# A change to a kernel

A Trainium2 kernel in raw Bass. Each change is traced through the code before it is run; then its result is given, and at the end why.

## The inputs

From the reference program:

~~~python
D_MODEL = 1024
BATCH = 1
SEQ = 1024
DEPTH = 1
DEC_BATCH = 8
DEC_SEQ = 8
PAST_LEN = 8192
PAGE_SIZE = 128
MIX_WIDTH = D_MODEL
WIDTH_A = MIX_WIDTH // 2
WIDTH_B = MIX_WIDTH - WIDTH_A
CHUNK = 128
HEADS_A = 8
HEAD_DIM_A = WIDTH_A // HEADS_A
POOL_WINDOWS = (2, 4, 8, 16)
POOL_GROUPS = len(POOL_WINDOWS)
POOL_GROUP_DIM = WIDTH_B // POOL_GROUPS
POOL_HIST = max(POOL_WINDOWS) - 1
PROJ_WIDTH = 2 * WIDTH_A + WIDTH_B
N_MEM = 256
X_HEADS = 4
X_HEAD_DIM = D_MODEL // X_HEADS
N_EXPERT_GROUPS = 4
EXPERTS_PER_GROUP = 4
N_EXPERTS = N_EXPERT_GROUPS * EXPERTS_PER_GROUP
TOP_K_INNER = 2
D_EXPERT = D_MODEL // 4
EPS = 1e-6
kernel_name = "hymba_gmlp_pool_hmoe_step"
~~~

## The kernel

This version passes the check below. Parts that the changes do not touch are left out, as marked.

~~~python
from contextlib import ExitStack
import numpy as np
import concourse.bass as bass
from concourse import mybir
F32 = mybir.dt.float32
I32 = mybir.dt.int32
BF16 = mybir.dt.bfloat16
F32R = mybir.dt.float32r
ALU = mybir.AluOpType
ACT = mybir.ActivationFunctionType
AX_X = mybir.AxisListType.X
ds = bass.ds
P = 128
D = 1024
KC = D // P
# ... lines 16 to 18 left out
NT = SEQ // P + 1
TS = NT - 1
WA = 512
HA, DHA = 8, 64
# ... lines 23 to 26 left out
MC = NM // P
XH, XD = 4, 256
DC = XD // P
EG, EE = 4, 4
NE = EG * EE
FE = 256
FC = FE // P
EPS = 1e-6
PAIRS = 2 * (SEQ + ROWS_S)
NTILE = (PAIRS + NE * (P - 1)) // P
MIN_TILES = -(-PAIRS // P)
NL2 = EG + NE
# ... lines 39 to 45 stand in the diff
NCST = 4 + NT + NTAB + NE + P + 2 * NT
WHOLE = 1.5 * 2 ** 23
KB = 1024
X_AT = 182 * KB + 768
# ... lines 50 to 87 left out
def bcast(ap, n):
    return ap.rearrange("p (a o) -> p a o", o=1).to_broadcast([ap.shape[0], ap.shape[1], n])
def bcast4(ap, n):
    return ap.rearrange("p a (b o) -> p a b o", o=1).to_broadcast([ap.shape[0], ap.shape[1], ap.shape[2], n])
def front_stage(nc, io, keep, base, x1_dram, kt_dram, vt_dram):
    sem = Sems(nc, keep["all"], "f")
    def at(n, s, kb, d=F32):
        return nc.alloc_sbuf_tensor_at("f_" + n, s, d, offset=base + int(kb * KB))
    ps, ident, nhalf, gcol = keep["ps"], keep["ident"], keep["nhalf"], keep["gcol"]
# ... lines 97 to 103 left out
    W = 160
# ... lines 105 to 114 left out
    junk, junkv = at("junk", [P, D], W + 52, BF16), at("junkv", [P, WA], W + 54, BF16)
    mixed = at("mixed", [P, WA], W + 55)
    bias = at("bias", [P, 2, HA], W + 57)
    st = at("st", [P, 24], W + 57.25)
# ... lines 119 to 126 left out
    c_ld, m_ld, wk0_ld, win_ld = sem("c_ld"), sem("m_ld", MC), sem("wk0_ld", 2), sem("win_ld", 3)
    rg_ld, x_ld, mix_ld, band_ld = sem("rg_ld", 2), sem("x_ld", 3), sem("mix_ld"), sem("band_ld")
    rhi_ok, rlo_ok, whi_ok, wlo_ok = (sem(n) for n in ("rhi_ok", "rlo_ok", "whi_ok", "wlo_ok"))
    const_ok, kv_ps, nat_ok, kT_ps, kT_ok = (sem(n) for n in ("const_ok", "kv_ps", "nat_ok", "kT_ps", "kT_ok"))
    k_st, v_st, kT_st, vT_ps, vT_ok = sem("k_st"), sem("v_st", 2), sem("kT_st"), sem("vT_ps"), sem("vT_ok")
    (sq_ok, r_ok, tr_ps, hTh_ok, hT_ok, v_ps, z_ps, u_ps, vg_ok, vsq_ok, vr_ok, v_ok, z_ok,
     u_ok, pool_ps, mix_ps, mixed_ok, poolT_ok, a_ok, y_ps, aT_ps, yh_ok, ah_ok, y_ok, aT_ok, out_ps, x1_ok) = (
        sem(n) for n in ("sq_ok", "r_ok", "tr_ps", "hTh_ok", "hT_ok", "v_ps", "z_ps",
                         "u_ps", "vg_ok", "vsq_ok", "vr_ok", "v_ok", "z_ok", "u_ok", "pool_ps", "mix_ps", "mixed_ok",
                         "poolT_ok", "a_ok", "y_ps", "aT_ps", "yh_ok", "ah_ok", "y_ok", "aT_ok", "out_ps", "x1_ok"))
    x1_st, cv_st, smp_st = sem("x1_st", 3), sem("cv_st"), sem("smp_st")
    WIN = (1, 2, 0)
    ORD = [TS] + list(range(TS))
# ... lines 140 to 143 left out
    def sp_program(sp, start_attention):
# ... lines 145 to 219 left out
    def pool_program(pool):
        pool.memset(ident[:, :], 0.0).then_inc(const_ok, 1)
        pool.memset(nhalf[:, :], -0.5).then_inc(const_ok, 1)
        pool.wait_ge(const_ok, 2)
        pool.affine_select(out=ident[:, :], in_=ident[:, :], compare_op=ALU.not_equal, fill=1.0, base=0,
                           pattern=[[-1, P]], channel_multiplier=1).then_inc(const_ok, 1)
        def rms(c, n, width, ok):
            pool.tensor_scalar(st[:, c + 1:c + 2], st[:, c:c + 1], 1.0 / width, EPS, ALU.mult, ALU.add).then_inc(ok, 1)
            pool.wait_ge(ok, 2 * n + 1)
            pool.tensor_tensor(st[:, c + 2:c + 3], st[:, c + 1:c + 2], nhalf[:, :], ALU.pow).then_inc(ok, 1)
        for m in range(MC):
            pool.wait_ge(sq_ok, m + 1)
            rms(4 * m, m, D, r_ok)
        def x_rms(s):
            pool.wait_ge(sq_ok, MC + s + 1)
            if s >= 2:
                pool.wait_ge(vg_ok, s - 1)
                pool.wait_ge(z_ok, s - 1)
                pool.wait_ge(u_ok, s - 1)
            rms(8 + 4 * (s % 2), MC + s, D, r_ok)
        x_rms(0)
        pool.wait_ge(mix_ld, 16 * 9)
        pool.affine_select(out=wsTs[:, :, :], in_=wsTs[:, :, :], compare_op=ALU.is_ge, fill=0.0, base=0,
                           pattern=[[0, HA], [1, ROWS_S]], channel_multiplier=-1).then_inc(const_ok, 1)
        pool.tensor_tensor(w_pool[:, :, :].rearrange("p g n -> p (g n)"), w_pool[:, :, :].rearrange("p g n -> p (g n)"),
                           mixed[:, :], ALU.mult).then_inc(const_ok, 1)
        pool.affine_select(out=wsT[:, :, :], in_=wsT[:, :, :], compare_op=ALU.is_ge, fill=0.0, base=0,
                           pattern=[[0, HA], [1, P]], channel_multiplier=-1).then_inc(const_ok, 1)
        for s in range(NT):
            if s + 1 < NT:
                x_rms(s + 1)
            pool.wait_ge(vsq_ok, s + 1)
            if s >= 1:
                pool.wait_ge(v_ok, s)
            rms(16, s, WA, vr_ok)
            if s == TS or s == 0:
                pool.wait_ge(v_ok, s + 1)
                dst = io["chunk_v_p"] if s else io["chunk_v_s"]
                pool.dma_start(dst, v[0:P if s else ROWS_S, :]).then_inc(cv_st, 16)
                pool.wait_ge(z_ok, s + 1)
                if s:
                    pool.dma_start(io["pool_p"], z[s % 2][P - HIST:P, :]).then_inc(smp_st, 16)
                else:
                    pool.dma_start(io["pool_s"][:, HIST - NL:HIST, :], z[0][0:ROWS_S, :]).then_inc(smp_st, 16)
    def act_program(act, start_attention):
# ... lines 265 to 293 left out
        def square(s):
            act.wait_ge(x_ld[s % 3], 16 * (s // 3 + 1))
            act.wait_ge(sq_ok, MC + s)
            if s >= 2:
                act.wait_ge(r_ok, 2 * (MC + s) - 2)
            act.activation(junk[:, :], xin[:, s % 3, :], ACT.Square,
                           accum_out=st[:, 8 + 4 * (s % 2):9 + 4 * (s % 2)]).then_inc(sq_ok, 1)
# ... lines 301 to 373 left out
    def dve_program(dve, start_attention):
# ... lines 375 to 460 left out
    def pe_program(pe, start_attention):
# ... lines 462 to 484 left out
        def turn(s):
            pe.wait_ge(x_ld[s % 3], 16 * (s // 3 + 1))
            pe.wait_ge(hT_ok, 2 * KC + s) if s else pe.wait_ge(kT_ok, MC)
            for c in range(KC):
                last = pe.transpose(ps[:, c // 4, c % 4 * P:(c % 4 + 1) * P], xin[:, s % 3, c * P:(c + 1) * P],
                                    ident[:, :])
            last.then_inc(tr_ps, 1)
# ... lines 492 to 537 left out
        def out(s):
            pe.wait_ge(aT_ok, s + 1)
            for h in range(2):
                if h == 0 and s >= 1:
                    pe.wait_ge(x1_ok, 2 * s - 1)
                if s == 0:
                    pe.wait_ge(rlo_ok, 4 * (5 + h))
                hi, lo = PLACE[4 + h][1:]
                last = split_product(pe, ps[:, 7 if h == 0 else 5, :],
                                     [((cTh[:, c, :], cTl[:, c, :]), (hi[:, c, :], lo[:, c, :])) for c in range(KC)])
                last.then_inc(out_ps, 1)
# ... lines 549 to 569 left out
        for s in range(NT + 1):
# ... lines 571 to 585 left out
            if s < NT:
# ... lines 587 to 591 left out
                if s >= 1:
                    pe.wait_ge(u_ok, s)
                project(s, 2, 2, u_ps)
            if s + 1 < NT:
                turn(s + 1)
# ... lines 597 to 603 stand in the diff
    F = keep["front"]
    sem = Sems(nc, keep["all"], "t")
    def at(n, s, kb, d=F32):
        return nc.alloc_sbuf_tensor_at("t_" + n, s, d, offset=base + int(kb * KB))
    X, ps, ident, nhalf = (keep[n] for n in ("x", "ps", "ident", "nhalf"))
# ... lines 609 to 623 left out
    VT = at("VT", [P, KC, NM], 210.75)
# ... lines 625 to 631 stand in the diff
    keep["attention_ld"] = [(q, 16 * 4) for q in kv_ld] + [(x_ld[0], 16 * 3), (x_ld[1], 16 * 4)]
    th_ps, hTh_ok, hT_ok, sq_ok, r_ok, zero_ok = (F[n] for n in ("tr_ps", "hTh_ok", "hT_ok", "sq_ok", "r_ok", "const_ok"))
    TH0, HT0 = MC + NT, 2 * KC + NT
    (hS_ok, qS_ps, qS_ok, qT_ps, qT_ok, fold_ps, fh_ok, fl_ok, ks_ps, max_ok, nb_ok, exp_ok, inv_ok,
     p_ok, tp_ps, pS_ok, pv_ps, oS_ok, oT_ps, oT_ok, outS_ps, sc_ps, pTh_ok, pT_ok, out_ps,
     x2_ok) = (sem(n) for n in (
# ... lines 638 to 677 left out
    def sp_program(sp):
        def load_x(t, which):
            sp.dma_start(X[:, t, :], x1_dram[t * P:(t + 1) * P, :]).then_inc(x_ld[which], 16)
# ... lines 681 to 690 left out
        for t in range(3, 7):
# ... lines 692 to 700 stand in the diff
        pool.memset(qT[:, :, :, :], 0.0).then_inc(zero_ok, 1)
        for n in range(NT):
            pool.wait_ge(sq_ok, TH0 + n + 1)
            pool.tensor_scalar(st[:, 4 * n + 1:4 * n + 2], st[:, 4 * n:4 * n + 1], 1.0 / D, EPS, ALU.mult,
                               ALU.add).then_inc(r_ok, 1)
            pool.wait_ge(r_ok, 2 * TH0 + 2 * n + 1)
            pool.tensor_tensor(st[:, 4 * n + 2:4 * n + 3], st[:, 4 * n + 1:4 * n + 2], nhalf[:, :],
                               ALU.pow).then_inc(r_ok, 1)
            if n == 0:
                pool.wait_ge(r_ok, 2 * TH0 + 2)
                pool.wait_ge(F["out_ps"], 2 * NT)
                for g in range(2):
                    rows = slice(g * ROWS_S, (g + 1) * ROWS_S)
# ... lines 714 to 726 stand in the diff
            act.wait_ge(fold_ps, k + 1)
            if k < KC:
                if k == 0:
                    act.wait_ge(zero_ok, 6 + 1)
                act.activation(WKh[:, k, :], wide(fold_bank(k)), ACT.Identity, scale=gxs[:, k:k + 1]).then_inc(fh_ok, 1)
            else:
                if k == KC + 4:
                    act.wait_ge(zero_ok, 6 + 4)
                act.copy(VWh[k - KC][:, :], wide(fold_bank(k))).then_inc(fh_ok, 1)
        def exps(k, bank, out, scale):
            act.wait_ge(nb_ok, k + 1)
            c = XH * (k % 3)
            for h in range(XH):
                last = act.activation(out[:, h * NM:(h + 1) * NM], wide(bank)[:, h * NM:(h + 1) * NM], ACT.Exp,
                                      bias=sm[:, 1, c + h:c + h + 1], scale=scale,
# ... lines 742 to 774 left out
        act.wait_ge(r_ok, 2 * TH0 + 4)
        exps(2, 2, E, st[:, 6:7])
        hi_hT(1)
        for t in range(TS + 1):
            if t >= 1:
                act.wait_ge(tp_ps, 2 + t)
                if t >= 2:
                    act.wait_ge(out_ps, 2 * (t - 1))
                act.copy(pTh[:, :, :], turned(4)).then_inc(pTh_ok, 1)
            if 1 <= t < TS:
                act.wait_ge(tp_ps, 2 + t)
                act.wait_ge(r_ok, 2 * TH0 + 2 * t + 4)
                exps(2 + t, 2, E, st[:, 4 * t + 6:4 * t + 7])
            if 1 <= t and t + 1 < TS:
# ... lines 789 to 801 stand in the diff
            if k < KC:
# ... lines 803 to 876 left out
        last.then_inc(x2_ok, 1)
        lo_hT(1)
        for t in range(TS + 1):
# ... lines 880 to 882 left out
            if 1 <= t < TS:
                maxima(2 + t, 2, (sc_ps, 2 * t + 2))
            if 1 <= t and t + 1 < TS:
# ... lines 886 to 905 stand in the diff
            pe.wait_ge(hT_ok, HT0)
            for c in range(KC):
                last = pe.transpose(ps[:, 0, c * ROWS_S:(c + 1) * ROWS_S], xS[0:ROWS_S, c * P:(c + 1) * P],
                                    ident[0:ROWS_S, 0:ROWS_S])
            last.then_inc(th_ps, 1)
        else:
            pe.wait_ge(hS_ok, 1)
            pe.wait_ge(wq_ld, 32)
            for c in range(KC):
                for g in range(2):
# ... lines 916 to 922 stand in the diff
                pe.wait_ge(F["x1_ok"], 2 * NT)
# ... lines 924 to 927 left out
            elif k == NF - 1:
                pe.wait_ge(hT_ok, HT0 + 1)
# ... lines 930 to 982 left out
        def turn(t):
            pe.wait_ge(x_ld[0 if t < 3 else 1 if t < 7 else 2], (48, 64, 16)[0 if t < 3 else 1 if t < 7 else 2])
            pe.wait_ge(hT_ok, HT0 + t) if t else pe.wait_ge(fl_ok, 14)
            for c in range(KC):
                last = pe.transpose(ps[:, c // 4, c % 4 * P:(c % 4 + 1) * P], X[:, t, c * P:(c + 1) * P], ident[:, :])
            last.then_inc(th_ps, 1)
        def scores(t, n):
            if n == 0:
                pe.wait_ge(hT_ok, HT0 + t + 1)
                pe.wait_ge(exp_ok, 2 + t) if t else pe.wait_ge(oT_ok, 1)
            split_product(pe, ps[:, 2 + n, :], [((hTh[t % 2][:, c, :], hTl[t % 2][:, c, :]), (WKh[:, c, n * 512:(n + 1) * 512],
                                                                               WKl[:, c, n * 512:(n + 1) * 512]))
                                                for c in range(KC)]).then_inc(sc_ps, 1)
# ... lines 996 to 1001 stand in the diff
        def out(t, n):
            pe.wait_ge(pT_ok, t + 1)
            if t:
                pe.wait_ge(x2_ok, 2 * t + n)
            elif n == 0:
                pe.wait_ge(x2_ok, 1)
            split_product(pe, ps[:, 6 + n, :], [((pTh[:, j, :], pTl[:, j, :]), (VWh[j][:, n * 512:(n + 1) * 512],
                                                                               VWl[j][:, n * 512:(n + 1) * 512]))
                                                for j in range(KC)]).then_inc(out_ps, 1)
# ... lines 1011 to 1044 left out
        last.then_inc(outS_ps, 1)
        pe.wait_ge(fl_ok, NF)
        turn(1)
        for t in range(TS):
            if t + 1 < TS:
                scores(t + 1, 0)
            turn_probs(t)
            if t + 1 < TS:
# ... lines 1053 to 1062 stand in the diff
        nonlocal top
        top -= -(-int(np.prod(shape[1:])) * 4 // 64) * 64
# ... lines 1065 to 1071 stand in the diff
    sb("tok", [P, NT])
    sb("pad", [P, 2])
# ... lines 1074 to 1080 stand in the diff
        sp.dma_start(dst, src).then_inc(keep["rc_ld"], 16)
    keep["routing_loads"] = len(consts)
def load_piece(sp, io, keep, n, p):
    at = n % RING * FC * D
    sp.dma_start(keep["raw"][p][:, at:at + FC * D], io["w_e"][n * P:(n + 1) * P, p * FC * D:(p + 1) * FC * D]).then_inc(
        keep["w_ld"][p], 16)
def routing_stage(nc, io, keep, base, h_dram, acc_dram):
    sem = Sems(nc, keep["all"], "r")
    X, ps, ident, nhalf, xs = (keep[n] for n in ("x", "ps", "ident", "nhalf", "xs"))
    WT, IDX, TAB, GATE = (keep[n] for n in ("wt", "idx", "tab", "gate"))
    A_ = keep["att"]
    K2 = 2 * NT
    NTHR = NT
# ... lines 1094 to 1101 stand in the diff
        size = int(np.prod(s[1:])) * (2 if d == BF16 else 4)
        t = nc.alloc_sbuf_tensor_at("r_" + n, s, d, offset=place[part])
# ... lines 1104 to 1114 stand in the diff
    HS = sb("c", "HS", [P, NT, EE])
    m = {n: sb("c", n, [P, NT]) for n in ("gmax", "gsum", "gp", "kg", "k1", "k2", "m1", "m2", "dm", "ex", "den", "rden")}
# ... lines 1117 to 1133 left out
    te, te2 = sb("b", "te", [P, NTAB, NE], BF16), nc.alloc_sbuf_tensor_at("r_te2", [P, NTAB, NE], F32, offset=base + 20 * KB)
    irow_b = sb("a", "irow_b", [P, P], BF16)
# ... lines 1136 to 1145 stand in the diff
    thr = cst[:, 4:4 + NTHR]
    c = 4 + NTHR
# ... lines 1148 to 1156 stand in the diff
            t = ORD[n]
            sp.wait_ge(A_["x2_ok"], 2 * n + 1)
            sp.dma_start(acc_dram[t * P:(t + 1) * P, :], X[:, t, :]).then_inc(keep["acc_st"], 16)
        for n in range(TS - 1):
            store(n)
        sp.wait_ge(A_["sc_ps"], 2 * TS)
        for n in range(RING):
            for p in (1, 2):
                if n:
                    sp.wait_ge(keep["w_ld"][p], 16 * n)
                load_piece(sp, io, keep, n, p)
        sp.wait_ge(A_["out_ps"], 2 * TS)
        for n in range(RING):
            if n:
                sp.wait_ge(keep["w_ld"][0], 16 * n)
            load_piece(sp, io, keep, n, 0)
        sp.wait_ge(xs_ok, NT)
        for n in range(TS - 1, NT):
# ... lines 1175 to 1239 stand in the diff
        act.wait_ge(A_ok, 1)
        act.activation(An[:, 1, :, :], A[:, :, :], ACT.Identity, scale=p1).then_inc(pA_ok, 1)
# ... lines 1242 to 1279 stand in the diff
        for n in range(NT):
            last = pe.matmul(ps[:, 6, (n + 1) * NE:(NT + 1) * NE].rearrange("p (t e) -> p t e", e=NE), ones_b[:, :],
                             Ms[:, n:n + 1, :].to_broadcast([P, NT - n, NE]), start=False, stop=(n == NT - 1))
        last.then_inc(cnt_ps, 1)
        pe.wait_ge(nA_ok, 1)
        pe.wait_ge(pA_ok, 1)
        for i in range(K2):
            pe.wait_ge(big_ok, i + 1)
            last = pe.matmul(ps[:, 7, 0:2 * NTILE].rearrange("p (a n) -> p a n", a=2), big_b[:, i, :], An[:, :, i, :],
                             start=(i == 0), stop=(i == K2 - 1))
        last.then_inc(idx_ps, 1)
    def pe_gates(pe):
        pe.wait_ge(G_ok, 1)
        for i in range(K2):
            last = pe.matmul(ps[:, 4, 0:3 * NTILE].rearrange("p (a n) -> p a n", a=3), big_b[:, i, :], G[:, :, i, :],
# ... lines 1295 to 1310 stand in the diff
            count[0] += 1
            ins.then_inc(step_ok, 1)
# ... lines 1313 to 1319 stand in the diff
        for i in range(2):
# ... lines 1321 to 1327 stand in the diff
            then(v(t4a[:, :, :], x, bcast(top, 4), ALU.is_equal))
            then(v(t4a[:, :, :], t4a[:, :, :], f4, ALU.mult))
# ... lines 1330 to 1332 left out
        v(d4[:, :, :], GL, bcast(m["gmax"][:, :], 4), ALU.subtract).then_inc(d_ok, 1)
# ... lines 1334 to 1405 left out
    def dve_tables(dve):
# ... lines 1407 to 1425 left out
        dve.wait_ge(gate_ps, 1)
        then(dve.tensor_copy(GATE[:, :], ps[:, 4, 0:NTILE]))
# ... lines 1428 to 1434 stand in the diff
        pe.matmul(out, xh, wl, start=False, stop=False)
        last = pe.matmul(out, xl, wh, start=False, stop=(n == len(pairs) - 1))
    return last
def experts_stage(nc, io, keep, h_dram, acc_dram):
    PIECE = FC * D
    assert 2 * PIECE == KC * 2 * FE
    sem = Sems(nc, keep["all"], "e")
    def at(n, s, kb, d=F32):
        return nc.alloc_sbuf_tensor_at("e_" + n, s, d, offset=keep["base"] + int(kb * KB))
    ps, ident, IDX, IDXR, IDXF, TAB, GATE, X, st = (
        keep[n] for n in ("ps", "ident", "idx", "idxr", "idxf", "tab", "gate", "x", "ast"))
    Wh, Wl, raw, w_ld = keep["Wh"], keep["Wl"], keep["raw"], keep["w_ld"]
    xTh, xTl = ([at(f"xT{n}{i}", [P, KC, P], 144 + 8 * i + (0 if n == "h" else 4), F32R) for i in range(2)] for n in "hl")
    xg, ring = keep["xg"], X[:, 0:4, :]
    aTh, aTl = (at(f"aT{n}", [P, FC, P], 176 if n == "h" else 177, F32R) for n in "hl")
    sg = at("sg", [P, FE], 178)
    nhalf = keep["nhalf"]
    done, gf = X[:, 4:4 + DONE, :], X[:, TS - 1, :]
    junk = at("junk", [P, D], 172, BF16)
    x_ld, a_ld, y_st, acc_st = sem("x_ld", XG), sem("a_ld"), sem("y_st"), keep["acc_st"]
# ... lines 1455 to 1461 stand in the diff
                         "y_ok"))
    turned = ps[:, 0:2, :].rearrange("p b (c t) -> p (b c) t", t=P)
# ... lines 1464 to 1469 left out
    def end(eng, e, row=3):
# ... lines 1471 to 1481 left out
    def sp_program(sp):
# ... lines 1483 to 1493 left out
    def pool_program(pool):
# ... lines 1495 to 1509 left out
        def scatter(j):
            pool.wait_ge(y_ok, 2 * j + 2)
            if j:
                pool.wait_ge(y_st, 16 * j)
# ... lines 1514 to 1521 stand in the diff
        def factors(j):
            c = 3 * (j % 2)
            pool.wait_ge(sq_ok, SQ0 + j + 1)
            pool.tensor_scalar(st[:, c + 1:c + 2], st[:, c:c + 1], 1.0 / D, EPS, ALU.mult, ALU.add).then_inc(r_ok, 1)
            pool.wait_ge(r_ok, 2 * SQ0 + 2 * j + 1)
            pool.tensor_tensor(st[:, c + 2:c + 3], st[:, c + 1:c + 2], nhalf[:, :], ALU.pow).then_inc(r_ok, 1)
        def finish(j, signal):
            pool.wait_ge(f_ok, j - EARLY + 1)
            if j > EARLY and signal is f_st:
                pool.wait_ge(f_st, 16 * (j - EARLY))
# ... lines 1532 to 1555 left out
    def act_program(act):
# ... lines 1557 to 1573 left out
        def square(j):
            act.wait_ge(y_ok, 2 * j + 2)
            act.wait_ge(sq_ok, SQ0 + j)
            if j >= EARLY + 2:
                act.wait_ge(f_ok, j - EARLY - 1)
            c = 3 * (j % 2)
            act.activation(junk[:, :], ring[:, j % 4, :], ACT.Square, accum_out=st[:, c:c + 1]).then_inc(sq_ok, 1)
# ... lines 1581 to 1600 left out
    def dve_program(dve, tables):
# ... lines 1602 to 1662 left out
    def pe_program(pe, gates):
        def turn(j, like):
            pe.wait_ge(x_ld[j % XG], 16 * (j // XG) + 16)
            if like >= 1:
                pe.wait_ge(xT_ok, j)
            for c in range(KC):
                last = pe.transpose(ps[:, c // 4, c % 4 * P:(c % 4 + 1) * P], xg[:, j % XG, c * P:(c + 1) * P],
                                    ident[:, :])
            last.then_inc(tr_ps, 1)
# ... lines 1672 to 1720 left out
def build(nc, io):
# ... lines 1722 to 1724 left out
    h_dram = nc.dram_tensor("h_rows", [NT * P, D], F32, kind="Internal").ap()
    acc_dram = nc.dram_tensor("acc_rows", [NT * P, D], F32, kind="Internal").ap()
    with ExitStack() as ctx:
        sb = lambda c, n, s, d=F32: c.enter_context(nc.sbuf_tensor(n, s, d))
        keep = {"all": ctx}
        keep["ps"] = ctx.enter_context(nc.psum_tensor("ps", [P, 8, 512], F32))
        keep["ident"] = sb(ctx, "ident", [P, P])
        keep["nhalf"] = sb(ctx, "nhalf", [P, 1])
        keep["gcol"] = sb(ctx, "gcol", [P, 4 * KC + NG])
        keep["ast"], keep["asm"], keep["gxs"] = sb(ctx, "ast", [P, 4 * NT]), sb(ctx, "asm", [P, 3, 3 * XH]), sb(ctx, "gxs", [P, KC])
        base = -(-nc.sbuf_base // 64) * 64
        x_at = base + X_AT
# ... lines 1737 to 1744 stand in the diff
        keep["idxr"] = nc.alloc_sbuf_tensor_at("idxr", [P, NTILE], I32, offset=x_at - 1216)
        keep["idxf"] = nc.alloc_sbuf_tensor_at("idxf", [P, NTILE], I32, offset=x_at - 1344)
        keep["tab"] = nc.alloc_sbuf_tensor_at("tab", [P, 5, NTAB], I32, offset=x_at - 1088)
        routing_buffers(nc, x_at - 1344, keep)
        keep["base"] = base
        for i, (n, d) in enumerate((("Wh", F32R), ("Wl", F32R), ("raw", F32))):
# ... lines 1751 to 1760 stand in the diff
        with nc.Block() as block:
            @block.sync
            def _(sp):
                front[0](sp, att[0][0])
                att[0][1](sp)
                route[0](sp)
                experts[0](sp)
# ... lines 1768 to 1775 stand in the diff
                front[2](act, att[2][0])
                att[2][1](act, route[2][0])
                route[2][1](act)
# ... lines 1779 to 1791 left out
def kernel(**inputs):
    import concourse.bacc as bacc
    from concourse.bass_utils import run_bass_kernel_spmd
    np_in = {k: np.asarray(v) for k, v in inputs.items()}
    nc = bacc.Bacc("TRN2", target_bir_lowering=False, num_devices=1, dynamic_dma_scratch_size=4096)
    arrays, io = {}, {}
    def give(name, a):
        a = np.ascontiguousarray(a)
        arrays["in_" + name] = a
        io[name] = nc.dram_tensor("in_" + name, a.shape, mybir.dt.from_np(a.dtype), kind="ExternalInput").ap()
# ... lines 1802 to 1811 left out
    gcol = np.concatenate([np_in[n].reshape(KC, P).T for n in ("g_mem", "g_mix", "g_xattn", "g_ffn")]
# ... lines 1813 to 1843 left out
    give("vc", vc.reshape(NB, P, 2 * D))
    give("g_ffn", np_in["g_ffn"])
    give("g_final", np_in["g_final"].reshape(1, D))
# ... lines 1847 to 1855 stand in the diff
    order = np.r_[TS, np.arange(TS)]
    give("cst", np.concatenate([np.arange(4, 0, -1), [-1], P * np.arange(1, NT), np.arange(NTAB),
                                np.diff(at, prepend=0), np.arange(P), np.tile(order, 2)]).astype(f)[None])
# ... lines 1859 to 1872 left out
        io[n] = nc.dram_tensor("out_" + n, s, F32, kind="ExternalOutput").ap().rearrange(views[n])
# ... lines 1874 to 1877 left out
~~~

## The check

Each version is built for the chip and then run in the instruction-level simulator with its race detector on. The run must end, and the outputs must be finite and agree with the reference within bounds. A version can fail by a data race, a semaphore race, a deadlock, NaN or inf, wrong values, a read of memory that it has not written, or a refusal by the build. The simulator fills memory that was never written with NaN and refuses most reads of bytes that still belong to an earlier tile. The race detector takes semaphore waits and drains, with what follows from them, as order. Queue order serves between TensorE's matmuls and transposes, except in the row-tile case below; on another engine it does not order a compute instruction's write after an earlier compute instruction's read, whatever the distance. It also counts as data races, when nothing orders them, two engines on one PSUM bank and 32-partition quadrant, reads included; two matmuls from different row tiles of one tiling mode into one bank and quadrant; and two Pool instructions in which different Q7 cores both read or both write the same 16 partitions, the cores being counted from each operand's start partition. A wait on an engine's compute instruction covers its earlier compute instructions. Most reads of SBUF or PSUM bytes last written under another tensor's name are refused, padding included.

## Change 1, to the kernel above

~~~diff
--- before.py
+++ after.py
@@ -39,7 +39,7 @@
 RING = 3
 XG = 3
 DONE = 3
-XS = 6
+XS = 2
 NLP = P // 4
 EARLY = EG
 NTAB = NTILE + 2
@@ -597,7 +597,7 @@
             if s >= 1:
                 out(s - 1)
     keep["front"] = dict(c_ld=c_ld, v_ps=v_ps, z_ps=z_ps, u_ps=u_ps, y_ps=y_ps, aT_ps=aT_ps, out_ps=out_ps, x1_ok=x1_ok, x1_st=x1_st, kT_st=kT_st, cv_st=cv_st,
-                         smp_st=smp_st, tr_ps=tr_ps, hTh_ok=hTh_ok, hT_ok=hT_ok, sq_ok=sq_ok, r_ok=r_ok, const_ok=const_ok, u_ok=u_ok, yh_ok=yh_ok, junk=junk)
+                         smp_st=smp_st, tr_ps=tr_ps, hTh_ok=hTh_ok, hT_ok=hT_ok, sq_ok=sq_ok, r_ok=r_ok, vsq_ok=vsq_ok, vr_ok=vr_ok, aT_ok=aT_ok, const_ok=const_ok, u_ok=u_ok, yh_ok=yh_ok, junk=junk)
     return sp_program, pool_program, act_program, dve_program, pe_program
 def attention_stage(nc, io, keep, base, x1_dram, kt_dram, vt_dram):
     SCALE = float(XD) ** -0.5
@@ -625,7 +625,7 @@
     hTh, hTl = ([at(f"hT{n}{i}", [P, KC, P], (160, 12)[i] + (0 if n == "h" else 4), F32R) for i in range(2)] for n in "hl")
     E = at("E", [P, D], 170)
     pTh, pTl = at("pTh", [P, KC, P], 4, F32R), at("pTl", [P, KC, P], 8, F32R)
-    junk = [at(f"junk{i}", [P, D], (170, 178)[i], BF16) for i in range(2)]
+    junk = [at(f"junk{i}", [P, D], (170, 168)[i], BF16) for i in range(2)]
     st, sm, gxs = keep["ast"], keep["asm"], keep["gxs"]
     wq_ld, wqT_ld, xS_ld, kt_ld, vt_ld, wo_ld = (sem(n) for n in ("wq_ld", "wqT_ld", "xS_ld", "kt_ld", "vt_ld", "wo_ld"))
     kv_ld, x_ld = sem("kv_ld", 4), sem("x_ld", 3)
@@ -692,9 +692,9 @@
             load_x(t, 1)
         sp.wait_ge(fold_ps, NF)
         load_x(7, 2)
-        sp.wait_ge(sq_ok, TH0 + NT)
+        sp.wait_ge(x2_ok, 1)
         load_routing_buffers(sp, io, keep)
-    def pool_program(pool):
+    def pool_program(pool, row_factors):
         pool.wait_ge(F["c_ld"], 16)
         pool.tensor_scalar(gxs[:, :], gx, SCALE, None, ALU.mult).then_inc(zero_ok, 1)
         pool.wait_ge(F["u_ps"], NT)
@@ -714,13 +714,20 @@
                     pool.wait_ge(zero_ok, 6 + 2 + g)
                     pool.tensor_copy(xS2[rows, :], xS[rows, g * 512:(g + 1) * 512]).then_inc(zero_ok, 1)
                 pool.wait_ge(zero_ok, 6 + 4)
+            if n >= 3:
+                row_factors(pool, n - 3)
+        for n in range(NT - 3, TS):
+            row_factors(pool, n)
     def act_early(act):
         act.wait_ge(xS_ld, 32)
         act.wait_ge(sq_ok, TH0)
         act.activation(F["junk"][:, :], xS[:, :], ACT.Square, accum_out=st[:, 0:1]).then_inc(sq_ok, 1)
-    def act_program(act, start_routing):
+    def act_program(act, routing):
+        row_square, row_turned, row_logits = routing
         def square(t):
             act.wait_ge(x_ld[0 if t < 3 else 1 if t < 7 else 2], (48, 64, 16)[0 if t < 3 else 1 if t < 7 else 2])
+            if t == 2:
+                act.wait_ge(outS_ps, 1)
             act.wait_ge(sq_ok, TH0 + t + 1)
             act.activation(junk[t >= 2][:, :], X[:, t, :], ACT.Square, accum_out=st[:, 4 * t + 4:4 * t + 5]).then_inc(sq_ok, 1)
         def fold_hi(k):
@@ -789,13 +796,17 @@
                 hi_hT(t + 1)
             if t + 2 < TS:
                 square(t + 2)
-            if t == TS - 1:
-                start_routing(act)
+            if t >= 1:
+                row_turned(act, t - 1)
+                row_logits(act, t - 1)
+            if t < TS:
+                row_square(act, t)
     def dve_early(dve):
         dve.wait_ge(th_ps, TH0 + 1)
         dve.tensor_tensor(hS[:, :, :], ps[:, 0, :].rearrange("p (c r) -> p c r", r=ROWS_S), bcast(gx, ROWS_S),
                           ALU.mult).then_inc(hS_ok, 1)
-    def dve_program(dve, scaled):
+    def dve_program(dve, routing):
+        scaled, listed = routing
         def fold_lo(k):
             dve.wait_ge(fh_ok, k + 1)
             b = fold_bank(k)
@@ -886,20 +897,15 @@
                 lo_hT(t + 1)
             if 1 <= t < TS:
                 normalise(2 + t, E[:, :])
-            if t == TS - 1:
-                scaled(dve, 0)
-                scaled(dve, 1)
-            if t == TS:
-                for n in range(2, XS):
-                    scaled(dve, n)
+            if t >= 3:
+                listed(dve, t - 3)
             if t >= 1:
                 for h in range(2):
-                    if t == TS and h == 1:
-                        scaled(dve, XS)
-                        scaled(dve, XS + 1)
                     dve.wait_ge(out_ps, 2 * (t - 1) + h + 1)
                     x = X[:, t - 1, h * 512:(h + 1) * 512]
                     dve.tensor_tensor(x, x, ps[:, 6 + h, :], ALU.add).then_inc(x2_ok, 1)
+            if t < TS:
+                scaled(dve, t)
     def pe_early(pe, part):
         if part == 0:
             pe.wait_ge(xS_ld, 32)
@@ -916,7 +922,8 @@
                     last = pe.matmul(ps[g * ROWS_S:(g + 1) * ROWS_S, 1, :], hS[:, c, :], w_q[:, c, g * 512:(g + 1) * 512],
                                      start=(c == 0), stop=(c == KC - 1))
             last.then_inc(qS_ps, 1)
-    def pe_program(pe, turn_scaled):
+    def pe_program(pe, routing):
+        row_turn, row_logits, row_list = routing
         def fold(k):
             b = fold_bank(k)
             if k == 0:
@@ -996,6 +1003,10 @@
         def turn_probs(t):
             pe.wait_ge(p_ok, 3 + t)
             pe.wait_ge(pT_ok, t) if t else pe.wait_ge(oT_ok, 2)
+            if t:
+                pe.wait_ge(keep["lgT_ok"], t)
+            if t >= 2:
+                pe.wait_ge(keep["lgS_ok"], t - 1)
             for j in range(KC):
                 last = pe.transpose(ps[:, 4 + j // 4, j % 4 * P:(j % 4 + 1) * P], E[:, j * P:(j + 1) * P], ident[:, :])
             last.then_inc(tp_ps, 1)
@@ -1053,10 +1064,12 @@
                 scores(t + 1, 1)
             if t + 2 < TS:
                 turn(t + 2)
-            if t == TS - 1:
-                turn_scaled(pe, 0)
-            for n in range(2):
-                out(t, n)
+            out(t, 0)
+            row_turn(pe, t)
+            out(t, 1)
+            row_logits(pe, t)
+            if t:
+                row_list(pe, t - 1)
     return ((sp_early, sp_program), pool_program, (act_early, act_program), (dve_early, dve_program), (pe_early, pe_program))
 def routing_buffers(nc, top, keep):
     def sb(name, shape):
@@ -1065,7 +1078,7 @@
         keep[name] = nc.alloc_sbuf_tensor_at("r_" + name, shape, F32, offset=top)
     sb("gffn", [P, D])
     sb("wr", [P, KC, NLP])
-    sb("bcol", [P, 1])
+    sb("brow", [P, NL2])
     sb("stack", [P, NL2])
     sb("before", [P, P])
     sb("cst", [P, NCST])
@@ -1074,7 +1087,7 @@
     keep["rc_ld"] = Sems(nc, keep["all"], "r")("c_ld")
 def load_routing_buffers(sp, io, keep):
     consts = [(keep["gffn"][:, :], io["g_ffn"].to_broadcast([P, D])), (keep["wr"][:, :, :], io["w_r"]),
-              (keep["bcol"][:, :], io["b_r"]), (keep["stack"][:, :], io["stack"]), (keep["before"][:, :], io["before"]),
+              (keep["brow"][:, :], io["b_r"].to_broadcast([P, NL2])), (keep["stack"][:, :], io["stack"]), (keep["before"][:, :], io["before"]),
               (keep["cst"][:, :], io["cst"].to_broadcast([P, NCST])), (keep["tok"][:, :], io["tok"]),
               (keep["pad"][:, :], io["pad"])]
     for dst, src in consts:
@@ -1094,8 +1107,8 @@
     LATER = 16.0
     IDXR, IDXF = keep["idxr"], keep["idxf"]
     ORD = [TS] + list(range(TS))
-    gffn, wr, bcol, stack, before, cst, tok, pad, c_ld = (
-        keep[n] for n in ("gffn", "wr", "bcol", "stack", "before", "cst", "tok", "pad", "rc_ld"))
+    gffn, wr, brow, stack, before, cst, tok, pad, c_ld = (
+        keep[n] for n in ("gffn", "wr", "brow", "stack", "before", "cst", "tok", "pad", "rc_ld"))
     place = {"a": base + 144 * KB, "b": base + 32 * KB, "c": base + 56 * KB}
     upto = {"a": base + 160 * KB, "b": base + 48 * KB, "c": base + 72 * KB}
     def sb(part, n, s, d=F32):
@@ -1104,11 +1117,12 @@
         place[part] += -(-size // 64) * 64
         assert place[part] <= upto[part]
         return t
-    hT = [nc.alloc_sbuf_tensor_at(f"r_hT{i}", [P, KC, P], F32, offset=base + (12 + 4 * i) * KB) for i in range(2)]
-    lgT = sb("a", "lgT", [P, NT, P])
+    hT = nc.alloc_sbuf_tensor_at("r_hT", [P, KC, P], F32, offset=base)
+    lgT = [nc.alloc_sbuf_tensor_at(f"r_lgT{i}", [P, P], F32, offset=base + 28 * KB + 512 * i) for i in range(2)]
+    lgS = nc.alloc_sbuf_tensor_at("r_lgS", [P, NT, NL2], F32, offset=base + 29 * KB)
+    st = nc.alloc_sbuf_tensor_at("r_st", [P, 4 * NT], F32, offset=base + 30 * KB - 256)
+    junk = nc.alloc_sbuf_tensor_at("r_junk", [P, D], BF16, offset=base + 30 * KB)
     ones_b, before_b = sb("a", "ones_b", [P, P], BF16), sb("a", "before_b", [P, P], BF16)
-    junk = sb("a", "junk", [P, D], BF16)
-    st = sb("a", "st", [P, 4 * NT])
     big_b = sb("b", "big_b", [P, K2, P], BF16)
     d4, t4a, t4b, G1, sel = (sb("c", n, [P, NT, 4]) for n in ("d4", "t4a", "t4b", "G1", "sel"))
     H = sb("c", "H", [P, 2, NT, EE])
@@ -1136,10 +1150,10 @@
     nrow_b, second = sb("a", "nrow_b", [P, K2], BF16), sb("a", "second", [P, K2])
     sec = sb("c", "sec", [P, NTILE])
     ones_ok, h_st = sem("ones_ok"), keep["h_st"]
-    sq_ok, r_ok, tr_ps, hT_ok = (keep["front"][n] for n in ("sq_ok", "r_ok", "tr_ps", "hT_ok"))
-    SQ0, HT0 = MC + 2 * NT, 2 * KC + NT + TS
-    (xs_ok, lg_ps, lgT_ok, lgt_ps, bf_ok, step_ok, d_ok, e_ok, M_ok, cnt_ps, A_ok, pA_ok, nA_ok, big_ok, idx_ps, G_ok,
-     gate_ps) = (sem(n) for n in ("xs_ok", "lg_ps", "lgT_ok", "lgt_ps", "bf_ok", "step_ok", "d_ok", "e_ok", "M_ok", "cnt_ps",
+    sq_ok, r_ok, tr_ps, hT_ok, wr_ok = (keep["front"][n] for n in ("vsq_ok", "vr_ok", "aT_ps", "aT_ok", "const_ok"))
+    lgT_ok, lgS_ok = keep["lgT_ok"], keep["lgS_ok"]
+    (xs_ok, lg_ps, lgt_ps, bf_ok, step_ok, d_ok, e_ok, M_ok, cnt_ps, A_ok, pA_ok, nA_ok, big_ok, idx_ps, G_ok,
+     gate_ps) = (sem(n) for n in ("xs_ok", "lg_ps", "lgt_ps", "bf_ok", "step_ok", "d_ok", "e_ok", "M_ok", "cnt_ps",
                                   "A_ok", "pA_ok", "nA_ok", "big_ok", "idx_ps", "G_ok", "gate_ps"))
     idx_ok, routed = keep["idx_ok"], keep["routed"]
     fall4 = cst[:, 0:4]
@@ -1148,9 +1162,8 @@
     itile = cst[:, c:c + NTAB]
     c += NTAB
     moves, irow, nrow, p1 = cst[:, c:c + NE], cst[:, c + NE:c + NE + P], cst[:, c + NE + P:c + NE + P + K2], pad[:, 1:2]
-    BT = lambda n: slice(4, 6) if n % 2 else slice(0, 2)
-    logit = lambda n: ps[:, (2, 3, 6)[n % 3], 0:P]
-    lg = ps[:, 7, 0:NT * NL2].rearrange("p (t n) -> p t n", n=NL2)
+    logit, row = ps[:, 4, 0:P], ps[:, 4, P:P + NL2]
+    lg = lgS[:, :, :]
     rank, total = ps[:, 6, 0:NT * NE].rearrange("p (t e) -> p t e", e=NE), ps[:, 6, NT * NE:(NT + 1) * NE]
     def sp_program(sp):
         def store(n):
@@ -1175,65 +1188,51 @@
             store(n)
         sp.wait_ge(keep["acc_st"], 16 * NT)
         sp.dma_start(X[:, TS - 1, :], io["g_final"].to_broadcast([P, D])).then_inc(keep["front"]["c_ld"], 16)
+    def row_factors(pool, n):
+        pool.wait_ge(sq_ok, NT + n + 1)
+        pool.tensor_scalar(st[:, 4 * n + 1:4 * n + 2], st[:, 4 * n:4 * n + 1], 1.0 / D, EPS, ALU.mult, ALU.add).then_inc(
+            r_ok, 1)
+        pool.wait_ge(r_ok, 2 * NT + 2 * n + 1)
+        pool.tensor_tensor(st[:, 4 * n + 2:4 * n + 3], st[:, 4 * n + 1:4 * n + 2], nhalf[:, :], ALU.pow).then_inc(r_ok, 1)
     def pool_program(pool):
         pool.wait_ge(A_["sc_ps"], 2 * TS)
         pool.memset(ones_b[:, :], 1.0).then_inc(ones_ok, 1)
-        for n in range(NT):
-            pool.wait_ge(sq_ok, SQ0 + n + 1)
-            pool.tensor_scalar(st[:, 4 * n + 1:4 * n + 2], st[:, 4 * n:4 * n + 1], 1.0 / D, EPS, ALU.mult,
-                               ALU.add).then_inc(r_ok, 1)
-            pool.wait_ge(r_ok, 2 * SQ0 + 2 * n + 1)
-            pool.tensor_tensor(st[:, 4 * n + 2:4 * n + 3], st[:, 4 * n + 1:4 * n + 2], nhalf[:, :],
-                               ALU.pow).then_inc(r_ok, 1)
-    AHEAD = XS
-    def square(act, n):
-        act.wait_ge(sq_ok, SQ0 + n)
+        row_factors(pool, TS)
+    def row_square(act, n):
+        if n:
+            act.wait_ge(sq_ok, NT + n)
         act.wait_ge(A_["x2_ok"], 2 * n + 1)
         act.activation(junk[:, :], X[:, ORD[n], :], ACT.Square, accum_out=st[:, 4 * n:4 * n + 1]).then_inc(sq_ok, 1)
-    def act_early(act):
-        act.wait_ge(A_["sc_ps"], 2 * TS)
-        for n in range(AHEAD):
-            square(act, n)
+    def row_turned(act, n):
+        act.wait_ge(xs_ok, n + 1)
+        act.dma_start(h_dram[ORD[n] * P:(ORD[n] + 1) * P, :], xs[n % XS]).then_inc(h_st[n % XS], 16)
+        act.wait_ge(tr_ps, NT + n + 1)
+        if n >= 1:
+            act.wait_ge(lg_ps, n)
+        act.copy(hT[:, :, :], ps[:, 4:6, :].rearrange("p b (c t) -> p (b c) t", t=P)).then_inc(hT_ok, 1)
+    def row_logits(act, n):
+        act.wait_ge(lg_ps, n + 1)
+        if n >= 2:
+            act.wait_ge(lgt_ps, n - 1)
+        act.copy(lgT[n % 2][:, :], logit).then_inc(lgT_ok, 1)
     def act_program(act):
-        def copy_logits(n):
-            act.wait_ge(lg_ps, n + 1)
-            act.activation(lgT[:, n, :], logit(n), ACT.Identity, bias=bcol[:, :]).then_inc(lgT_ok, 1)
-        def store(n):
-            act.wait_ge(xs_ok, n + 1)
-            act.dma_start(h_dram[ORD[n] * P:(ORD[n] + 1) * P, :], xs[n % XS]).then_inc(h_st[n % XS][0], 16)
-        act.wait_ge(c_ld, 16 * keep["routing_loads"])
-        for n in range(3):
-            store(n)
-        square(act, XS)
-        for n in range(NT):
-            act.wait_ge(tr_ps, SQ0 + n + 1)
-            if n >= 2:
-                act.wait_ge(lg_ps, n - 1)
-            act.copy(hT[n % 2][:, :, :], ps[:, BT(n), :].rearrange("p b (c t) -> p (b c) t", t=P)).then_inc(hT_ok, 1)
-            if n == 0:
-                for q in range(3, XS):
-                    store(q)
-                square(act, XS + 1)
-                act.copy(before_b[:, :], before[:, :]).then_inc(bf_ok, 1)
-                act.copy(irow_b[:, :], irow).then_inc(bf_ok, 1)
-            if n == 1:
-                store(XS)
-                square(act, XS + 2)
-            if n == 2:
-                store(XS + 1)
-            if n == NT - 1:
-                store(XS + 2)
-            if n >= 2:
-                copy_logits(n - 2)
-        copy_logits(NT - 2)
-        copy_logits(NT - 1)
+        row_turned(act, TS)
+        act.copy(before_b[:, :], before[:, :]).then_inc(bf_ok, 1)
+        act.copy(irow_b[:, :], irow).then_inc(bf_ok, 1)
+        row_logits(act, TS)
         act.wait_ge(d_ok, 1)
         act.activation(t4b[:, :, :], d4[:, :, :], ACT.Exp).then_inc(e_ok, 1)
         act.wait_ge(A_["out_ps"], 2 * TS)
-        for q, stored in h_st[XS - 2:]:
-            act.wait_ge(q, stored + 16)
+        act.wait_ge(lg_ps, NT)
+        for q in range(XS):
+            act.wait_ge(h_st[q], 16 * len(range(q, NT, XS)))
+        act.wait_ge(lgt_ps, NT)
+        act.wait_ge(e_ok, 1)
         for p in range(2):
             act.wait_ge(keep["w_ld"][p], 16)
+            if p == 1:
+                act.wait_ge(M_ok, 1)
+                act.wait_ge(d_ok, 2)
             act.copy(keep["Wh"][p][:, 0:FC * D], keep["raw"][p][:, 0:FC * D]).then_inc(keep["hi_ok"][p], 1)
         act.wait_ge(d_ok, 2)
         act.activation(m["ex"][:, :], m["dm"][:, :], ACT.Exp).then_inc(e_ok, 1)
@@ -1242,38 +1241,35 @@
         act.activation(warm[:, :], nhalf[:, :], ACT.Silu)
         act.wait_ge(keep["w_ld"][2], 16)
         act.copy(keep["Wh"][2][:, 0:FC * D], keep["raw"][2][:, 0:FC * D]).then_inc(keep["hi_ok"][2], 1)
-    def turn(pe, n):
-        pe.wait_ge(xs_ok, n + 1)
+    def row_turn(pe, n):
+        pe.wait_ge(A_["x2_ok"], 2 * n + 1)
+        if n >= 1:
+            pe.wait_ge(hT_ok, NT + n)
+            pe.wait_ge(lgT_ok, n)
         if n >= 2:
-            pe.wait_ge(hT_ok, HT0 + n - 1)
+            pe.wait_ge(lgS_ok, n - 1)
         for c in range(KC):
-            last = pe.transpose(ps[:, BT(n).start + c // 4, c % 4 * P:(c % 4 + 1) * P], xs[n % XS][:, c * P:(c + 1) * P],
-                                ident[:, :])
+            last = pe.transpose(ps[:, 4 + c // 4, c % 4 * P:(c % 4 + 1) * P], X[:, ORD[n], c * P:(c + 1) * P], ident[:, :])
         last.then_inc(tr_ps, 1)
+    def row_logits_ps(pe, n):
+        pe.wait_ge(hT_ok, NT + n + 1)
+        if n == 0:
+            pe.wait_ge(wr_ok, 6 + 5)
+        for c in range(KC):
+            g = c % 4 * NLP
+            last = pe.matmul(logit[g:g + NLP, :], wr[:, c, :], hT[:, c, :], start=(c < 4), stop=(c >= 4))
+        last.then_inc(lg_ps, 1)
+    def row_list(pe, n):
+        pe.wait_ge(lgT_ok, n + 1)
+        if n >= 1:
+            pe.wait_ge(lgS_ok, n)
+        pe.matmul(row, lgT[n % 2][:, :], stack[:, :], start=True, stop=True).then_inc(lgt_ps, 1)
     def pe_program(pe):
-        def logits(n):
-            pe.wait_ge(hT_ok, HT0 + n + 1)
-            if n >= 3:
-                pe.wait_ge(lgT_ok, n - 2)
-            elif n == 2:
-                pe.wait_ge(A_["x2_ok"], 2 * TS + 1)
-            for c in range(KC):
-                g = c % 4 * NLP
-                last = pe.matmul(logit(n)[g:g + NLP, :], wr[:, c, :], hT[n % 2][:, c, :], start=(c < 4), stop=(c >= 4))
-            last.then_inc(lg_ps, 1)
-        def turn_logits(n):
-            pe.wait_ge(lgT_ok, n + 1)
-            pe.matmul(ps[:, 7, n * NL2:(n + 1) * NL2], lgT[:, n, :], stack[:, :], start=True, stop=True).then_inc(lgt_ps, 1)
-        pe.wait_ge(c_ld, 16 * keep["routing_loads"])
+        row_turn(pe, TS)
+        row_logits_ps(pe, TS)
+        row_list(pe, TS - 1)
+        row_list(pe, TS)
         pe.wait_ge(ones_ok, 1)
-        for n in range(1, NT):
-            turn(pe, n)
-            logits(n - 1)
-            if n >= 3:
-                turn_logits(n - 3)
-        logits(NT - 1)
-        for n in range(NT - 3, NT):
-            turn_logits(n)
         pe.wait_ge(bf_ok, 2)
         pe.wait_ge(M_ok, 1)
         pe.matmul(ps[:, 6, 0:(NT + 1) * NE], before_b[:, :], Ms[:, :, :].rearrange("p t e -> p (t e)"), start=True, stop=False)
@@ -1295,16 +1291,20 @@
                              start=(i == 0), stop=(i == K2 - 1))
         last.then_inc(gate_ps, 1)
     def scaled(dve, n):
-        dve.wait_ge(r_ok, 2 * SQ0 + 2 * n + 2)
         if n == 0:
             dve.wait_ge(c_ld, 16 * keep["routing_loads"])
-        if n == 2:
-            dve.wait_ge(A_["tp_ps"], 2 + TS)
+            gcol = keep["gcol"][:, 3 * KC:4 * KC]
+            dve.tensor_tensor(wr[:, :, :], wr[:, :, :], bcast(gcol, NLP), ALU.mult).then_inc(wr_ok, 1)
+        dve.wait_ge(r_ok, 2 * NT + 2 * n + 2)
         if n >= XS:
-            dve.wait_ge(tr_ps, SQ0 + n - XS + 1)
-            dve.wait_ge(h_st[n % XS][0], h_st[n % XS][1] + 16)
+            dve.wait_ge(h_st[n % XS], 16 * (n // XS))
         dve.scalar_tensor_tensor(out=xs[n % XS], in0=X[:, ORD[n], :], scalar=st[:, 4 * n + 2:4 * n + 3],
                                  in1=gffn[:, :], op0=ALU.mult, op1=ALU.mult).then_inc(xs_ok, 1)
+    def listed(dve, n):
+        dve.wait_ge(lgt_ps, n + 1)
+        dve.wait_ge(r_ok, 2 * NT + 2 * n + 2)
+        dve.scalar_tensor_tensor(out=lgS[:, n, :], in0=row, scalar=st[:, 4 * n + 2:4 * n + 3], in1=brow[:, :],
+                                 op0=ALU.mult, op1=ALU.add).then_inc(lgS_ok, 1)
     count = [0]
     def then_of(dve):
         def then(ins):
@@ -1313,7 +1313,10 @@
             dve.wait_ge(step_ok, count[0])
         return then
     def dve_program(dve):
-        scaled(dve, NT - 1)
+        for n in range(TS - 2, TS):
+            listed(dve, n)
+        scaled(dve, TS)
+        listed(dve, TS)
         then = then_of(dve)
         v, r = dve.tensor_tensor, dve.tensor_reduce
         dve.memset(Ms[:, NT, :], 0.0)
@@ -1321,7 +1324,7 @@
             dve.memset(scan[i][:, 0:NE], 0.0)
         for k in range(2):
             then(dve.tensor_scalar(MR[:, k, :, NE], tok[:, :], -1.0, 1000.0, ALU.add, ALU.mult))
-        dve.wait_ge(lgt_ps, NT)
+        dve.wait_ge(lgS_ok, NT)
         GL, EL = lg[:, :, 0:EG], lg[:, :, EG:NL2].rearrange("p t (g e) -> p t g e", e=EE)
         f4 = fall4.rearrange("p (o n) -> p o n", o=1).to_broadcast([P, NT, 4])
         def first_of(out, x, top, km):
@@ -1428,7 +1431,8 @@
         then(v(GATE[:, :], GATE[:, :], ps[:, 4, NTILE:2 * NTILE], ALU.add))
         v(GATE[:, :], GATE[:, :], ps[:, 4, 2 * NTILE:3 * NTILE], ALU.add).then_inc(routed, 1)
         dve.wait_ge(routed, 1)
-    return sp_program, pool_program, (act_early, act_program), (scaled, dve_program, dve_tables), (turn, pe_program, pe_gates)
+    return (sp_program, (row_factors, pool_program), ((row_square, row_turned, row_logits), act_program),
+            ((scaled, listed), dve_program, dve_tables), ((row_turn, row_logits_ps, row_list), pe_program, pe_gates))
 def split_product(pe, out, pairs):
     for n, ((xh, xl), (wh, wl)) in enumerate(pairs):
         pe.matmul(out, xh, wh, start=(n == 0), stop=False)
@@ -1455,7 +1459,7 @@
     g_ld, G0 = keep["front"]["c_ld"], 16
     f_ok, f_st, end_st = sem("f_ok"), sem("f_st"), keep["end_st"]
     sq_ok, r_ok = (keep["front"][n] for n in ("sq_ok", "r_ok"))
-    SQ0 = MC + 3 * NT - EARLY
+    SQ0 = MC + 2 * NT - EARLY
     hi_ok, lo_ok, idx_ok, routed = keep["hi_ok"], sem("lo_ok", 3), keep["idx_ok"], keep["routed"]
     tr_ps, xTh_ok, xT_ok, gu_ps, sg_ok, a_ok, aT_ps, aTh_ok, aT_ok, dn_ps, y_ok = (
         sem(n) for n in ("tr_ps", "xTh_ok", "xT_ok", "gu_ps", "sg_ok", "a_ok", "aT_ps", "aTh_ok", "aT_ok", "dn_ps",
@@ -1514,8 +1518,8 @@
             pool.indirect_dma_start(acc_dram[:, :], bass.IndirectOffsetOnAxis(ap=IDXR[:, j:j + 1], axis=0),
                                     ring[:, j % 4, :], None, bounds_check=NT * P - 1, oob_is_err=False).then_inc(y_st, 16)
         pool.wait_ge(idx_ok, 1)
-        for n, (q, stored) in enumerate(keep["h_st"]):
-            pool.wait_ge(q, stored + 16 * len(range(n, NT, XS)))
+        for n, q in enumerate(keep["h_st"]):
+            pool.wait_ge(q, 16 * len(range(n, NT, XS)))
         for j in range(XG):
             fetch(j)
         pool.wait_ge(routed, 1)
@@ -1737,8 +1741,7 @@
         assert x_at + NT * D * 4 <= nc.sbuf_usable_end
         keep["x"] = nc.alloc_sbuf_tensor_at("x", [P, NT, D], F32, offset=x_at)
         keep["xg"] = nc.alloc_sbuf_tensor_at("xg", [P, XG, D], F32, offset=base + 160 * KB)
-        keep["xs"] = [keep["xg"][:, i, :] for i in range(XG)] + [
-            nc.alloc_sbuf_tensor_at(f"xs{i}", [P, D], F32, offset=base + (20 + 4 * i) * KB)[:, :] for i in range(XS - XG)]
+        keep["xs"] = [nc.alloc_sbuf_tensor_at(f"xs{i}", [P, D], F32, offset=base + (20 + 4 * i) * KB)[:, :] for i in range(XS)]
         keep["gate"] = nc.alloc_sbuf_tensor_at("gate", [P, NTILE], F32, offset=x_at - 128)
         keep["wt"] = nc.alloc_sbuf_tensor_at("wt", [P, 2, NT], F32, offset=x_at - 256)
         keep["idx"] = nc.alloc_sbuf_tensor_at("idx", [P, NTILE], I32, offset=x_at - 384)
@@ -1751,10 +1754,10 @@
             keep[n] = [nc.alloc_sbuf_tensor_at(f"{n}{p}", [P, RING * FC * D], d, offset=base + (3 * min(i, 1) + p) * 24 * KB)
                        for p in range(3)]
         sem = Sems(nc, ctx, "k")
-        keep["w_ld"], keep["hi_ok"], keep["h_st"] = sem("w_ld", 3), sem("hi_ok", 3), sem("h_st", XG)
+        keep["w_ld"], keep["hi_ok"], keep["h_st"] = sem("w_ld", 3), sem("hi_ok", 3), sem("h_st", XS)
+        keep["lgT_ok"], keep["lgS_ok"] = sem("lgT_ok"), sem("lgS_ok")
         keep["acc_st"], keep["idx_ok"], keep["routed"], keep["end_st"] = sem("acc_st"), sem("idx_ok"), sem("routed"), sem("end_st", 2)
         front = front_stage(nc, io, keep, base, x1_dram, kt_dram, vt_dram)
-        keep["h_st"] = [(q, 0) for q in keep["h_st"]] + [(q, 16 * NT // 3) for q in keep["front"]["x1_st"]]
         att = attention_stage(nc, io, keep, base, x1_dram, kt_dram, vt_dram)
         route = routing_stage(nc, io, keep, base, h_dram, acc_dram)
         experts = experts_stage(nc, io, keep, h_dram, acc_dram)
@@ -1768,8 +1771,8 @@
             @block.gpsimd
             def _(pool):
                 front[1](pool)
-                att[1](pool)
-                route[1](pool)
+                att[1](pool, route[1][0])
+                route[1][1](pool)
                 experts[1](pool)
             @block.scalar
             def _(act):
@@ -1847,9 +1850,7 @@
     w_r = np.zeros((D, NLP), f)
     w_r[:, 0:NL2] = np.concatenate([np_in["w_group"][0], np_in["w_router"][0]], axis=1)
     give("w_r", chunks(w_r))
-    b_r = np.zeros((P, 1), f)
-    b_r[0:NL2, 0] = np.concatenate([np_in["b_group"][0], np_in["b_router"][0]])
-    give("b_r", b_r)
+    give("b_r", np.concatenate([np_in["b_group"][0], np_in["b_router"][0]])[None])
     give("stack", np.tile(np.eye(NLP, dtype=f)[:, 0:NL2], (P // NLP, 1)))
     give("before", np.triu(np.ones((P, P), f), 1))
     at = np.arange(NE) % RING * FC * D
~~~

### Trace

**Step 1. Hunks in order.**
- `XS` 6 to 2.
- The front dictionary exports `vsq_ok`, `vr_ok`, `aT_ok`.
- Attention `junk[1]` moves from 178 to 168 KB.
- SP loads the routing constants at `x2_ok` 1. Pool runs `row_factors` inside its loop.
- ACT runs `row_turned`, `row_logits`, `row_square` per `t`; DVE runs `listed(t-3)` and `scaled(t)` per `t`.
- PE: `turn_probs` gains waits on `lgT_ok` and `lgS_ok`; `row_turn`, `row_logits`, `row_list` follow inside the loop, in banks 4 and 5.
- `bcol` becomes `brow`.
- Routing buffers: `hT` at 0, `xs` at 20 and 24, `lgT` at 28, `lgS` at 29, `st` just under 30, `junk` at 30 KB.
- Routing counters move to the front's `vsq_ok`, `vr_ok`, `aT_ps` and `aT_ok`; `wr` is scaled by the gain under `const_ok`.
- Old routing loops go; tail calls cover row tile TS.
- Expert `SQ0` drops by NT; `h_st` becomes two plain semaphores; host `b_r` becomes one row.

**Step 2. Space of the new buffers.** `lgS` takes 9·20·4 = 720 bytes from 29 KB, and `st` starts at 29 KB + 768, so they are disjoint. `st` takes 144 of its 256 bytes; `junk` is 2 KB and ends at 32 KB. `xs` fills 20 to 28 KB, and the two `lgT` tiles fill 28 to 29 KB.
The constants sum to 4096+1024+128+128+512+896+64+64 = 6912 bytes below `x_at - 1344`. That is offset 178880 (174.69 KB) up to 185792. `E` ends at 174 KB, and the old `junk[1]` at 178 KB would have collided, which its move answers. What else lives at 0 to 4, 20 to 32 and 168 KB in attention is in lines left out.

**Step 3. Counts.** `vsq_ok` ends the front at NT, and `row_square(n)` takes it to NT+n+1, as `row_factors` expects. `vr_ok` starts at 2·NT likewise. `aT_ok` ends the front at NT, since `out(s)` waits for s+1. `const_ok`: the front gives 6, Pool gives `gxs` 7, `qT` 8 and two copies 10, so the `wr` scaling makes 11 = `6 + 5`. Could that increment meet Pool's wait for 9 or 10 early? DVE reaches it after `lo_hT(1)`, which needs `turn(1)`, which PE issues after `pe.wait_ge(fl_ok, NF)`. The folds contain ACT's wait for `6 + 4`, so the increment comes later. Expert squares start from MC+2·NT, which `SQ0 + EARLY` equals.

**Step 4. Banks 4 and 5: is every reader awaited?** After PE trip t-1 the bank holds `logit` of row t-1 and `row` of row t-2. ACT's copy of the former gives `lgT_ok` = t; DVE's `listed(t-2)` of the latter gives `lgS_ok` = t-1. `turn_probs(t)` waits for exactly these: `pe.wait_ge(keep["lgT_ok"], t)` and, from t = 2, `pe.wait_ge(keep["lgS_ok"], t - 1)`. `row_turn(t)` follows `out(t, 0)`, whose `pT_ok` t+1 covers the probability readers. The conflict the PSUM page of the Trainium skill describes, two engines in one bank and quadrant, is therefore guarded. Whether the guards can be met is the next question.

**Step 5. First trips.** PE trip 0: `scores(1,0)`, `turn_probs(0)`, `scores(1,1)`, `turn(2)`, `out(0,0)`, `row_turn(0)`, `out(0,1)`, `row_logits(0)`. ACT loop 1 serves `row_turned(0)`, which needs `xs_ok` 1 from DVE loop 0's `scaled(0)`. That needs Pool's `row_factors(0)` at n = 3, which first needs `square(2)`, issued in ACT loop 0 before `row_square(0)`. These advance. PE trip 1: `turn_probs(1)` waits for `lgT_ok` 1 from ACT loop 1; its new lgS wait is absent. At the end, `row_list(0)` gives `lgt_ps` 1, needing only `lgT_ok` 1. It also advances.

**Step 6. PE trip 2.** `scores(3,0)` takes `sc_ps` to 7 (scores 0, 1, 2 gave 6). Then `turn_probs(2)` waits for `lgS_ok` ≥ 1. The sole increment is in `listed`, and `listed(0)` gives the value 1. Where does DVE issue it? `if t >= 3: listed(dve, t - 3)`, so `listed(0)` stands in DVE loop 3.

In loop 3, before it, stands `maxima(2 + t, 2, (sc_ps, 2 * t + 2))`, here `sc_ps` ≥ 8. The eighth increment is `scores(3, 1)`. In PE's loop that is issued after `turn_probs(t)`:
`scores(t + 1, 0)`, `turn_probs(t)`, `scores(t + 1, 1)`.
So PE is held at `turn_probs(2)` for `listed(0)`, and DVE cannot pass `maxima(5)` without `scores(3,1)` behind it.

**Step 7. Can either side escape?** Could `sc_ps` hold extra increments from the decode part? SP and Pool take `2 * TS` = 16 as the end of all scores, and `scores(t, n)` for t = 0..7 gives exactly 16, so 8 is `scores(3,1)`. A second path closes the same loop: `normalise(5)` needs `exps(5)` from ACT loop 3, which first passes `act.wait_ge(tp_ps, 2 + t)` = 5. `turn_probs(t)` pairs with `2 + (t + 1)`, so 5 is `turn_probs(2)` itself. Could `listed(0)` come from elsewhere? The tail calls `listed` only for TS-2, TS-1 and TS, after the loop. Engine queues issue in program order: the PSUM page calls VectorE FIFO, and on TensorE only weight loads are pulled ahead, not matmuls or their waits. No escape exists.

**Step 8. Is it general?** For any t from 2 to 6, `turn_probs(t)` needs `listed(t-2)`, in DVE loop t+1, whose `maxima` needs `scores(t+1,1)` after `turn_probs(t)`. The lag of three is one loop too long for the guard. Trip 2 is the first met.

**Step 9. Remaining places, briefly.** The `listed` operands are one PSUM tensor, a per-partition scalar and SBUF `brow`, which respects the one-PSUM-input limit. The norm factor commutes with the linear logits, and the bias is added after it. ACT waits for `h_st`, `lg_ps` NT and `lgt_ps` NT before overwriting 0 to 8 and 24 to 32 KB, and for `M_ok` and `d_ok` 2 before overwriting 24 to 32 KB. `te2` at 20 KB overlaps `xs[0]`; the lines that place its write are left out.

**Step 10. Weighing.** Any overlap fault in unseen buffer placements is only possible. The cycle between `turn_probs(2)`, `maxima(5)` and `listed(0)` rests on printed lines, does not depend on timing, and comes in the third trip of the attention loop. The forecast is a deadlock.

Verdict before the run: it deadlocks (chance of passing: 3 in 100).

### Result

The version failed with a data race.

~~~text
PsumBankConflict: PSUM bank conflict (core 0): Activation READ(ps) and the earlier PE WRITE(ps) both use PSUM bank 4, partitions 0-31, and nothing orders them: the earlier instruction is PE instruction #2225 and engine Activation is only synchronized with PE instructions through #2224.
Prior Instruction I-11922 :  PE Matmult wait:S[k_lgT_ok]>=1 out=[dt.float32@ps_set+2176:[[4096, 128], [1, 20]]] in=[dt.float32@r_stack_62_set:[[20, 128], [1, 20]], dt.float32@r_lgT0_162_set:[[128, 128], [1, 128]]] start_tensor_calc=True stop_tensor_calc=True tile_size=(128, 128) tile_position=(0, 0)  update:S[r_lgt_ps]++1
Current Instruction I-3048 : ACT TensorCopy wait:S[r_lg_ps]>=2 out=[dt.float32@r_lgT1_163_set:[[128, 128], [1, 128]]] in=[dt.float32@ps_set+2048:[[4096, 128], [1, 128]]]  update:S[k_lgT_ok]++1
~~~

## Trying a fix

The earlier PE instruction, #2225, is `row_list(0)`: it writes `row` at ps offset 2176 = 2048 + 128, in bank 4. Activation, running `row_logits(1)`, reads `logit` at 2048 in that bank. Its wait, `r_lg_ps` 2, covers PE only through #2224, the last matmul of `row_logits(1)`; `row_list(0)` is issued right after. The line `logit, row` put both into bank 4, where DVE's `listed` could meet ACT too. `row` needs its own bank: 5 is free after `hT_ok` and already guarded by `lgS_ok`. Step 6's cycle also stands, so `listed` must lag by two. At the tail, `row_square(TS)` is never issued; `listed(TS - 1)` precedes `scaled(TS)`, although `row_list(TS - 1)` follows a product that needs it; and the `g_final` load does not await `row_turn(TS)`, which reads `X[:, TS - 1, :]`.

~~~diff
--- before.py
+++ after.py
@@ -800,6 +800,5 @@
                 row_turned(act, t - 1)
                 row_logits(act, t - 1)
-            if t < TS:
-                row_square(act, t)
+            row_square(act, t)
     def dve_early(dve):
         dve.wait_ge(th_ps, TH0 + 1)
@@ -898,6 +897,6 @@
             if 1 <= t < TS:
                 normalise(2 + t, E[:, :])
-            if t >= 3:
-                listed(dve, t - 3)
+            if t >= 2:
+                listed(dve, t - 2)
             if t >= 1:
                 for h in range(2):
@@ -1163,5 +1162,5 @@
     c += NTAB
     moves, irow, nrow, p1 = cst[:, c:c + NE], cst[:, c + NE:c + NE + P], cst[:, c + NE + P:c + NE + P + K2], pad[:, 1:2]
-    logit, row = ps[:, 4, 0:P], ps[:, 4, P:P + NL2]
+    logit, row = ps[:, 4, 0:P], ps[:, 5, 0:NL2]
     lg = lgS[:, :, :]
     rank, total = ps[:, 6, 0:NT * NE].rearrange("p (t e) -> p t e", e=NE), ps[:, 6, NT * NE:(NT + 1) * NE]
@@ -1188,4 +1187,5 @@
             store(n)
         sp.wait_ge(keep["acc_st"], 16 * NT)
+        sp.wait_ge(tr_ps, 2 * NT)
         sp.dma_start(X[:, TS - 1, :], io["g_final"].to_broadcast([P, D])).then_inc(keep["front"]["c_ld"], 16)
     def row_factors(pool, n):
@@ -1314,7 +1314,6 @@
         return then
     def dve_program(dve):
-        for n in range(TS - 2, TS):
-            listed(dve, n)
         scaled(dve, TS)
+        listed(dve, TS - 1)
         listed(dve, TS)
         then = then_of(dve)
~~~

`logit` and `row` no longer share a bank, and `turn_probs(t)` still finds `listed(t - 2)` done, now in DVE loop t, whose inputs end with PE trip t - 1. The loop lists rows 0 to 6 and the tail 7 and 8; squares reach `sq_ok` 2 * NT, and `row_turn(TS)` brings `tr_ps` to 2 * NT. The main risk is a left-out line: the write of `te2` over `xs[0]`, or DVE waits before `d_ok` 2. A pass is likely. Chance of passing: 70 in 100.

The patched version passed the check.

The pass shows that the five edits together suffice; no run tested one alone, and the patched version was not run on a chip. The patch cures the fault: the bank move separates the accesses, and the other hunks answer waits and an overwrite that the printed lines show. It keeps the whole change. `listed(t - 2)` stands before the `x2_ok` additions, which then wait for it; by the printed waits it could also stand after them. The forecast's risks over `te2` and `d_ok` rested on left-out lines.

## Why change 1 failed

The deciding rule comes from the check and from the PSUM page of the Trainium skill: two engines may not touch one bank and quadrant together, even in disjoint columns. Before the change, the logits stood in banks 2, 3 and 6 and the turned list in bank 7.

A chip could be harmed too, whenever the two accesses overlap. That page measures a TensorE write against a ScalarE read as `PSUM_COLLISION`, mostly with wrong data read.

The trace in hindsight. Step 4 failed. It asked only whether the previous trip's readers were done before `turn_probs` and `row_turn`, and called the bank guarded. It never set `row_list(pe, t - 1)` against ACT's `row_logits(t)` in the same trip. Step 5 passed that matmul with "needing only `lgT_ok` 1". That is its true wait, and it is too weak for a shared bank: ACT's copy of row 1 ends only with `lgT_ok` 2.

The cycle of steps 6 to 8 holds in the printed code (not run), but it begins in trip 2, after the race in trip 1. The patched version lacks it, since `listed(dve, t - 2)` stands in DVE loop 2.

Step 1's "tail calls cover row tile TS" is false. Step 3's count per `row_square(n)` is right, but it did not ask whether the last call is made. Without it `row_factors(pool, TS)` would wait for ever (not run). The tail held another cycle (not run): `listed(TS - 1)` needs PE's `row_list(TS - 1)`, behind `row_logits_ps(TS)`, behind ACT's `row_turned(TS)`, which waits for `scaled(TS)`, issued after that `listed`. The patched version makes the last square inside ACT's loop and puts `scaled` first.

No step weighed the new reader of `X`: `row_turn` reads `X` where the old `turn` read `xs`, so `xs_ok` no longer covers PE before SP loads `g_final` (not run alone).

To carry over. When two PSUM results share a bank and quadrant, check each access to one, read or write, against every other engine's access to its neighbour, within the same loop trip as well as across trips. When a loop is split into per-trip calls plus a tail, count every helper's calls up to the last index. When a reader moves to another buffer, check again each wait that guards the overwriting of that buffer.
